# Transformer block with sparse and dilated attention and a gated feed-forward layer

A Trainium2 kernel in Tile, and a series of changes to it. Each change is traced through the code, then its result is given.

`plan` lists the weight units in the order of use, and `load_to` brings each into a `raw` tile by DMA on `sp`. Every half-unit before the quads becomes a job, each quad makes 14 and each down block one: ScalarE writes a rounded copy into `wh` and VectorE the remainder into `wl` (into kept slots in the last phase), and, except in `w1_unit`, `mm3` or `mm` issues three matmuls on TensorE from the two parts. `next_half` keeps this splitting up to four jobs ahead of the matmuls and runs the functions that `later` has delayed, while `side_hook` weaves attention steps between the matmuls. The feed-forward part treats gate and up weights and the two token halves as a two by two block product with seven multiplications, and adds the down projection into `hs`. Each engine issues in the written order, and the tracked tile dependencies make engines wait for one another.

## The inputs

The reference program's inputs, by name, type and shape:

~~~text
x: float32 [1, 512, 2048]
norm1_g: float32 [1, 2048]
w_in: float32 [1, 2048, 5656]
cmp_pe_k: float32 [1, 32, 128]
cmp_w1_k: float32 [1, 4096, 256]
cmp_w2_k: float32 [1, 256, 128]
cmp_pe_v: float32 [1, 32, 128]
cmp_w1_v: float32 [1, 4096, 256]
cmp_w2_v: float32 [1, 256, 128]
grp_norm_a: float32 [1, 1024]
grp_norm_b: float32 [1, 1024]
w_out: float32 [1, 2048, 2048]
norm2_g: float32 [1, 2048]
w_gate: float32 [1, 2048, 5632]
w_up: float32 [1, 2048, 5632]
w_down: float32 [1, 5632, 2048]
final_g: float32 [2048]
~~~

## The kernel

This version passes the check below. Parts that the changes do not touch are left out, as marked.

~~~python
import math
from collections import deque
from contextlib import ExitStack
import numpy as np
import concourse.bass as bass
import concourse.tile as tile
from concourse import mybir
from concourse._compat import with_exitstack
F32 = mybir.dt.float32
F32R = mybir.dt.float32r
AF = mybir.ActivationFunctionType
OP = mybir.AluOpType
S = 512
D = 2048
KB = D // 128
HD = 128
NH = 8
FF = 5632
FB = FF // 128
PH = 4
NPH = FB // PH
PASS2 = tuple(8 * b + a for a in range(8) for b in range(2))
EPS = 1e-6
BIG = 1e30
TWO = 1
AHEAD = (1, 2)
CLOSE = (1, 2, 3, 4)
OFF_QA, OFF_KA, OFF_VA, OFF_QB = 0, 1024, 2048, 3072
OFF_KC, OFF_VC, OFF_KS, OFF_VS, OFF_KW, OFF_VW, OFF_G = 4096, 4352, 4608, 4864, 5120, 5376, 5632
SM_G1, SM_G2, SM_GF, SM_GA, SM_GB, SM_PK, SM_PV = 0, 16, 32, 48, 56, 64, 96
NSM = 128
NCMP = 31
MH, ML, WH, WL = 32, 32, 16, 16
W1_AFTER = {"ks": (0, 0), "kw": (3, 3), "vs": (3, 3), "vw": (2, 2)}
def plan():
    p = [("c", u) for u in range(8)]
    n = 0
    for name in ("ks", "kw", "vs", "vw"):
        for half in range(2):
            p.append(("in", name, 0, half))
            for _ in range(W1_AFTER[name][half]):
                p.append(("w1", n))
                n += 1
    for j in range(NH):
        if j == 4:
            for name in ("ks", "kw", "vs", "vw"):
                for half in range(2):
                    p.append(("in", name, 1, half))
        for name in ("qb", "qa", "ka", "va"):
            for half in range(2):
                p.append(("in", name, j, half))
    for half in (1, 0):
        p += [("out", nb, half) for nb in (range(KB) if half else PASS2)]
    p += [("quad", f, q) for f in range(FB) for q in range(4)]
    return p
IN_OFF = {"ks": OFF_KS, "kw": OFF_KW, "vs": OFF_VS, "vw": OFF_VW, "qb": OFF_QB, "qa": OFF_QA,
          "ka": OFF_KA, "va": OFF_VA}
@with_exitstack
def block_kernel(ctx: ExitStack, tc: tile.TileContext, xt, wst, wdn, smalls, wg, w2c, bias, ident_in, out):
    nc = tc.nc
    ctx.enter_context(tc.manual_schedule())
    units = plan()
    pe, act, dve, pool_e, sp = nc.tensor, nc.scalar, nc.vector, nc.gpsimd, nc.sync
    base = ctx.enter_context(tc.tile_pool(name="base", bufs=1))
    wp = ctx.enter_context(tc.tile_pool(name="wp", bufs=1))
    ps = ctx.enter_context(tc.tile_pool(name="ps", bufs=1, space=bass.MemoryType.PSUM))
    def placed(pool, n, at, **kw):
        return pool.tile([128, n + 64], F32R, **kw)[:, at:at + n]
    sm = base.tile([128, NSM], F32, name="sm")
    ident = base.tile([128, 128], F32, name="ident")
    ones = base.tile([128, 128], F32, name="ones")
    slot = {x: base.tile([128, KB * S + 64], F32R, name="a" + x) for x in "hl"}
    ah = slot["h"][:, MH:MH + KB * S].rearrange("p (a b) -> p a b", b=S)
    al = slot["l"][:, ML:ML + KB * S].rearrange("p (a b) -> p a b", b=S)
    dve.memset(ones, 1.0)
    act.activation(ident[:, :1], ones[:, :1], AF.Copy)
    warm = ps.tile([128, 512], F32, tag="misc", name="warm")
    for _ in range(12):
        pe.matmul(warm[:, :128], ones, ones, start=True, stop=True)
    raws = {}
    state = {"dma": 0, "split": 0}
    LA = 4
    def load_to(n):
        while state["dma"] < min(n, len(units)):
            u = state["dma"]
            t = wp.tile([128, 1024], F32, tag="raw", name="raw", bufs=LA)
            for k in range(2 if u < TWO else 1):
                c = slice(512 * k, 512 * k + 512) if u < TWO else slice(0, 1024)
                sp.dma_start(t[:, c], wst[u][:, c])
            raws[u] = t
            state["dma"] += 1
# ... lines 92 to 95 left out
    def wsplit(even):
        return (placed(wp, 512, MH if even else WH, tag="wh", name="wh", bufs=5),
                placed(wp, 512, ML if even else WL, tag="wl", name="wl", bufs=5))
    class Job:
        def __init__(self, src, prep=None, post=None, load=None, dst=None, even=False):
            self.src, self.prep, self.post, self.load, self.dst, self.even = src, prep, post, load, dst, even
        def first(self):
            if self.load:
                self.load()
            if self.prep:
                self.prep()
            self.h, self.l = self.dst() if self.dst else wsplit(self.even)
            act.activation(self.h, self.src(), AF.Copy)
        def second(self):
            dve.tensor_tensor(self.l, self.src(), self.h.bitcast(F32), op=OP.subtract)
            if self.post:
                self.post()
    def half_of(u, k):
        return lambda: raws[u][:, 512 * k:512 * k + 512]
    for u, d in enumerate(units):
        if d[0] != "quad":
            for k in range(2):
                jobs.append(Job(half_of(u, k), load=lambda u=u: load_to(u + 1), even=True))
    n_plain = len(jobs)
    total = n_plain + 14 * FB + KB * NPH
    def split_to(n):
        while state["split"] < min(n + 1, len(jobs)):
            i = state["split"]
            jobs[i].first()
            if i:
                jobs[i - 1].second()
            state["split"] += 1
            if state["split"] == total:
                jobs[i].second()
    def mm3(o, wh, wl, mh, ml, start, stop):
        pe.matmul(o, wh, mh, start=start, stop=False)
        pe.matmul(o, wh, ml, start=False, stop=False)
        pe.matmul(o, wl, mh, start=False, stop=stop)
    pos = {"half": 0}
    side_hook = [lambda: None]
    def next_half():
        i = pos["half"]
        pos["half"] += 1
        split_to(i + (AHEAD[i] if i < len(AHEAD) else 3 if i < len(jobs) - KB - 1 else 4))
        if i < n_plain:
            load_to(i // 2 + LA)
        while lag and lag[0][0] <= i:
            lag.popleft()[1]()
        j = jobs[i]
        return j.h, j.l
    def later(n, f):
        i = len(lag)
        while i and lag[i - 1][0] > pos["half"] + n:
            i -= 1
        lag.insert(i, (pos["half"] + n, f))
    def flush():
        while lag:
            lag.popleft()[1]()
    def run_unit(subs):
        for k in range(0, len(subs), 4):
            h, l = next_half()
            for s in range(4):
                o, mh, ml, st, sp_ = subs[k + s]
                mm3(o, h[:, 128 * s:128 * s + 128], l[:, 128 * s:128 * s + 128], mh, ml, st, sp_)
                if s % 2:
                    side_hook[0]()
    class Rsqrt:
        def __init__(self, cols, width, eps=None):
            nt = len(cols)
            p = ps.tile([128, 512], F32, tag="misc", name="prs")
# ... lines 166 to 168 left out
            rs = base.tile([128, 8, 8], F32, tag="rs", name="rs", bufs=2)
            self.v, self.y, self.z = v, y, z = rs[:, 0, :nt], rs[:, 1, :nt], rs[:, 2, :nt]
            if eps is None:
                dve.tensor_scalar(v, p[:, :32 * nt:32], 1.0 / width, EPS, op0=OP.mult, op1=OP.add)
            else:
                dve.scalar_tensor_tensor(v, p[:, :32 * nt:32], 1.0 / width, eps, op0=OP.mult, op1=OP.add)
            act.activation(y, v, AF.Sqrt)
            dve.reciprocal(y, y)
            dve.scalar_tensor_tensor(z, y, -0.5, v, op0=OP.mult, op1=OP.mult)
            dve.tensor_tensor(z, z, y, op=OP.mult)
            dve.scalar_tensor_tensor(y, z, 1.5, y, op0=OP.add, op1=OP.mult)
        def invert(self):
            dve.tensor_tensor(self.z, self.v, self.y, op=OP.mult)
            dve.tensor_scalar(self.v, self.v, EPS, None, op0=OP.mult)
    class Spread:
        def __init__(self, col):
            self.n = col.shape[-1]
            self.r = base.tile([128, 512], F32, tag="r", name="r", bufs=1)
            for t in range(self.n):
                dve.tensor_scalar(self.r[:, 128 * t:128 * t + 128], ident, col[:, t:t + 1], None, op0=OP.mult)
        def __call__(self, copy=True, tag="misc", bufs=1):
            pb = ps.tile([128, 512], F32, tag=tag, name="prb", bufs=bufs)
            for t in range(self.n):
                c = slice(128 * t, 128 * t + 128)
                pe.matmul(pb[:, c], ones, self.r[:, c], start=True, stop=True)
            if not copy:
                return pb
            act.activation(self.r[:, :128 * self.n], pb[:, :128 * self.n], AF.Copy)
            return self.r
    def tokens(*accs):
        return [[a[:, 128 * t:128 * t + 128] for a in accs] for t in range(accs[0].shape[-1] // 128)]
    def split_act(i, src, gain):
        act.activation(ah[:, i, :], src, AF.Copy, scale=gain)
        dve.scalar_tensor_tensor(al[:, i, :], src, gain, ah[:, i, :].bitcast(F32), op0=OP.mult,
                                 op1=OP.subtract)
    attn = ExitStack()
    ap_ = attn.enter_context(tc.tile_pool(name="attn", bufs=1))
    osb = ap_.tile([128, KB, S], F32, name="osb")
    gates = ap_.tile([128, 4, 32], F32, name="gates")[:, :, :24]
    kc = ap_.tile([128, 64], F32, name="kc")
    acc = ap_.tile([128, 2, S], F32, name="acc")
    cmp_ = ExitStack()
    cp = cmp_.enter_context(tc.tile_pool(name="cmp", bufs=1))
    kvs = cp.tile([128, 2, 2, 16, 2, 2, 32], F32R, name="kvs")
    wgt = cp.tile([128, KB, 24], F32, name="wgt")
    wgs = cp.tile([128, KB, 2, 24], F32R, name="wgs")
# ... lines 215 to 218 left out
    def tmp(name="tmp"):
        return ap_.tile([128, S], F32, tag="tmp", name=name, bufs=3)
    sp.dma_start(sm, smalls)
    xc = {}
    def load_x(k):
        t = tmp("xc")
        sp.dma_start(t, xt[k])
        xc[k] = t
# ... lines 227 to 229 left out
    pc = [ps.tile([128, 512], F32, tag=t, name="pc", bufs=2) for t in ("proj", "proj", "sc", "sc")]
    def square(k, x):
        t = acc[:, 0, :] if k == 0 else cp.tile([128, S], F32, tag="ku", name="xsq", bufs=2)
        act.activation(t, x, AF.Square)
        if k:
            dve.tensor_tensor(acc[:, 0, :], acc[:, 0, :], t, op=OP.add)
# ... lines 236 to 251 left out
    pg = ps.tile([128, 512], F32, tag="o", name="pg")
# ... lines 253 to 259 left out
    def kv_low():
        if pend:
            l, u, h = pend.pop()
            dve.tensor_tensor(l, u, h.bitcast(F32), op=OP.subtract)
    def kv_part(s, g, v):
# ... lines 265 to 269 left out
        u = cp.tile([128, S], F32, tag="ku", name="ku", bufs=2)
# ... lines 271 to 284 left out
    def task():
        (tasks.popleft() if tasks else kv_low)()
    side_hook[0] = task
    def gates_out():
        t = tmp()
        dve.tensor_tensor(t[:48, :], pg[:48, :], r1[:48, :], op=OP.mult)
        p = ps.tile([128, 4, 128], F32, tag="misc", name="pgt")
        for b in range(4):
            pe.transpose(p[:, b, :48], t[:48, 128 * b:128 * b + 128], ident[:48, :48])
        act.activation(gates, p[:, :, :24], AF.Copy)
        dve.tensor_tensor(gates, gates, p[:, :, 24:48], op=OP.add)
        act.activation(gates, gates, AF.Sigmoid)
    hid = {}
    def w1_unit(n):
        s, i = divmod(n, 8)
        if n == 0:
            hid[0] = ps.tile([128, 512], F32, tag="t", name="phid", bufs=2)
            hid[1] = ps.tile([128, 512], F32, tag="t", name="phid", bufs=2)
# ... lines 303 to 314 left out
    def compressed(s):
        pt = ps.tile([128, 512], F32, tag="misc", name="phidt")
# ... lines 317 to 330 left out
        p2 = ps.tile([128, 512], F32, tag="misc", name="pcmp")
# ... lines 332 to 344 left out
    def in_unit(p, half):
        run_unit([(p, ah[:, 8 * half + k, :], al[:, 8 * half + k, :], half == 0 and k == 0,
                   half == 1 and k == 7) for k in range(8)])
    def kvq(tag):
        return ap_ if tag[1] in "sw" else late["pool"]
    def evac(p, tag, scale=None, keep=False):
        t = tmp()
        if scale is None:
            dve.tensor_tensor(t, p, r1, op=OP.mult)
        else:
            dve.scalar_tensor_tensor(t, p, scale, r1, op0=OP.mult, op1=OP.mult)
        ph, pl = (MH, ML) if tag[0] == "k" else (WH, WL)
        h = placed(kvq(tag), S, ph, tag=tag + "h", name=tag + "h")
        l = placed(kvq(tag), S, pl, tag=tag + "l", name=tag + "l")
        act.activation(h, t, AF.Copy)
        dve.tensor_tensor(l, t, h.bitcast(F32), op=OP.subtract)
        return (h, l, t) if keep else (h, l)
    def evac_v(p):
        t = tmp()
        dve.tensor_tensor(t, p, r1, op=OP.mult)
        return t
    def v_turn(t, tag):
        p = ps.tile([128, 512], F32, tag="misc", name="pv")
        for b in range(4):
            pe.transpose(p[:, 128 * b:128 * b + 128], t[:, 128 * b:128 * b + 128], ident)
        h = placed(kvq(tag), S, WH, tag=tag + "h", name=tag + "h")
        l = placed(kvq(tag), S, WL, tag=tag + "l", name=tag + "l")
        act.activation(h, p, AF.Copy)
        dve.tensor_tensor(l, p, h.bitcast(F32), op=OP.subtract)
        return (h, l)
    SCALE = -1.0 / math.sqrt(HD)
    def load_bias(i):
        b = late["pool"].tile([128, 640], F32, tag="bias", name="bias", bufs=2)
        sp.dma_start(b, bias[i])
        return b
    class Att:
        def __init__(self, kind, q, k, v, bias_t, gate, o, first, last, done=None):
            self.kind, self.q, self.k, self.v, self.bias = kind, q, k, v, bias_t
            self.gate, self.o, self.first, self.last, self.done = gate, o, first, last, done
            self.e = {}
            self.s_steps = [self.cmp_s] if kind == "cmp" else [lambda: self.s([3]), lambda: self.s([2]),
                                                               lambda: self.s([1, 0])]
            self.t_steps = [self.cmp_t, self.cmp_pv] if kind == "cmp" else [
                lambda: self.t([3]), lambda: self.t([2]), lambda: self.t([1, 0]), self.pv]
        def scale_rows(self, e, den, t, guard):
            if guard:
                dve.tensor_scalar(den, den, 1e-30, None, op0=OP.max)
            dve.reciprocal(den, den)
            if self.gate is None:
                dve.tensor_scalar(e, e, den, None, op0=OP.mult)
            else:
                dve.tensor_scalar(e, e, den, gates[:, t, self.gate:self.gate + 1], op0=OP.mult, op1=OP.mult)
        def s(self, tiles):
            p = ps.tile([128, 512], F32, tag="sc", name="psc", bufs=2)
            e = late["pool"].tile([128, 128 * sum(t + 1 for t in tiles)], F32, tag=f"e{tiles[0]}", name="e")
            st = late["pool"].tile([128, 4], F32, tag="st", name="st", bufs=4)
# ... lines 401 to 421 left out
        def t(self, tiles):
            p = ps.tile([128, 512], F32, tag="t", name="pt", bufs=2)
# ... lines 424 to 437 left out
        def pv(self):
            vh, vl = self.v()
            if self.first:
                self.o["p"] = ps.tile([128, 512], F32, tag="o", name="po")
# ... lines 442 to 451 left out
        def cmp_s(self):
            p = ps.tile([128, 512], F32, tag="sc", name="psc", bufs=2)
            e = late["pool"].tile([128, 4, 32], F32, tag="ec", name="ec")
            e3 = late["e3"]
            st = late["pool"].tile([128, 16], F32, tag="stc", name="stc", bufs=2)
# ... lines 457 to 471 left out
        def cmp_t(self):
            p = ps.tile([128, 512], F32, tag="t", name="pt", bufs=2)
            for t in range(4):
                pe.transpose(p[:96, 128 * t:128 * t + 128], late["e3"][:, t, :, :], ident)
            src = p.rearrange("p (b q) -> p b q", q=128)
            act.activation(et_h[:96, 0:4, :], src[:96], AF.Copy)
            dve.tensor_tensor(et_h[64:96, 0:4, :], src[64:96], et_h[64:96, 0:4, :].bitcast(F32), op=OP.subtract)
        def cmp_pv(self):
            self.o["p"] = ps.tile([128, 512], F32, tag="o", name="po")
            pe.matmul(self.o["p"], self.v(), et_h[:96, 0:4, :], start=True, stop=False)
# ... lines 482 to 484 left out
    SLACK = 2
    def step():
        now[0] += 1
        for _ in range(2):
# ... lines 489 to 506 left out
            else:
                if cur["s"] is None and queue and len(cur["ready"]) == 0:
                    if isinstance(queue[0], Att):
                        cur["s"] = queue.popleft()
# ... lines 511 to 514 left out
                a = cur["s"]
                if a is not None:
                    t = cur["t"]
                    if t is not None and t.kind != "cmp" and a.kind != "cmp" and cur["ti"] <= cur["si"]:
                        continue
                    a.s_steps[cur["si"]]()
# ... lines 521 to 526 left out
    def idle():
        return not queue and cur["s"] is None and cur["t"] is None and not cur["ready"]
    class V:
        def __init__(self, x=None):
            self.x = x
        def ready(self):
            return self.x is not None
        def __call__(self):
            return self.x
    first_acc = {0: True, 1: True}
    def head_done(i, grp):
        def f(p):
            act.activation(osb[:, i, :], p, AF.Copy)
            a = acc[:, grp, :]
            if first_acc[grp]:
                act.activation(a, p, AF.Square)
                first_acc[grp] = False
            else:
                t = tmp("osq")
                act.activation(t, p, AF.Square)
                pool_e.tensor_tensor(a, a, t, op=OP.add)
        return f
    def proj_block(upto=None):
        return ps.tile([128, 512], F32, tag="proj", name="pp", bufs=2)
    kv = {}
    n1 = 0
    def kv_group(g, w1):
        nonlocal n1
        for name in ("ks", "kw", "vs", "vw"):
            p = proj_block()
            for half in range(2):
                in_unit(p, half)
                if w1:
                    if name == "ks" and half == 0:
                        gates_out()
                    if W1_AFTER[name][half]:
                        while tasks or pend:
                            task()
                    for _ in range(W1_AFTER[name][half]):
                        w1_unit(n1)
                        n1 += 1
# ... lines 568 to 577 left out
    late["pool"] = attn.enter_context(tc.tile_pool(name="attn2", bufs=1))
    et_h = placed(late["pool"], 13 * 128, MH, name="et_h").rearrange("p (a b) -> p a b", b=128)
    et_l = placed(late["pool"], 13 * 128, ML, name="et_l").rearrange("p (a b) -> p a b", b=128)
    late["e3"] = late["pool"].tile([128, 4, 3, 32], F32, name="ecs")
# ... lines 582 to 587 left out
    for j in range(NH):
# ... lines 589 to 598 left out
        queue.append(Att("cmp", q, kc[:, 32 * g:32 * g + 32],
                         V(et_h[:96, 7 + 3 * g, :]), bb, 3 * j, o, True, False))
        queue.append(Att("sel", q, kv["ks"], kv["vs"], bb, 3 * j + 1, o, False, False))
        queue.append(Att("win", q, kv["kw"], kv["vw"], bb, 3 * j + 2, o, False, True, head_done(8 + j, 1)))
        p = proj_block()
        for half in range(2):
# ... lines 605 to 611 left out
        queue.append(Att("dil", q, k, v, ba, None, {}, True, True, head_done(j, 0)))
        p = proj_block()
        for half in range(2):
            in_unit(p, half)
            if j == NH - 1 and half == 0:
                for i in range(8):
                    later(i // 2, lambda i=i: split_act(i, osb[:, 8 + i, :], sm[:, SM_GB + i:SM_GB + i + 1]))
        t = evac_v(p)
        queue.append(lambda t=t, v=v: setattr(v, "x", v_turn(t, "va")))
    base_u = units.index(("quad", 0, 0))
    dn_loads = deque((p, nb) for p in range(NPH - 1) for nb in range(KB))
    dn = {}
    def load_dn():
        if dn_loads:
            k = dn_loads.popleft()
            dn[k] = wp.tile([128, 512], F32, tag="rawd", name="rawd", bufs=2)
            sp.dma_start(dn[k], wdn[k[0], k[1]])
    fin = []
    def load_fin(n):
        while len(fin) < min(n, KB // 2):
            k = 2 * len(fin)
            fin.append(wp.tile([128, 1024], F32, tag="raw", name="fin", bufs=LA))
            sp.dma_start(fin[-1].rearrange("p (n c) -> p n c", n=2), wdn[NPH - 1, k:k + 2].rearrange("n p c -> p n c"))
    def quad_jobs(f, order):
        u = base_u + 4 * f
        def q(i, k):
            return raws[u + i][:, 512 * k:512 * k + 512]
        def comb(o, a, b, op):
            return lambda: dve.tensor_tensor(o(), a(), b(), op=op)
        def nxt(i):
            return lambda: load_to(u + 4 + i + 1)
        r = {}
        for k in range(2):
            A11, A21, A22, A12 = (lambda i=i, k=k: q(i, k) for i in range(4))
            if f == 0:
                def s1(A11=A11, A21=A21, A22=A22):
                    comb(A11, A11, A21, OP.subtract)()
                    comb(A21, A21, A22, OP.add)()
                r["P1", k] = Job(A11, load=nxt(-1))
                r["P5", k] = Job(A21, prep=s1)
                r["P7", k] = Job(A11)
                r["P4", k] = Job(A22)
            else:
                r["P1", k] = Job(A11)
                r["P7", k] = Job(A11, prep=comb(A11, A11, A21, OP.subtract))
                r["P4", k] = Job(A22, post=comb(A21, A21, A22, OP.add))
                r["P5", k] = Job(A21)
            r["P6", k] = Job(A22, prep=comb(A22, A22, A11, OP.subtract))
            r["P2", k] = Job(A12)
            r["P3", k] = Job(A12, prep=comb(A12, A12, A22, OP.subtract))
        if f + 1 < FB:
            if f == 0:
                r["P6", 1].post = nxt(1)
                r["P3", 1].post = nxt(3)
            else:
                r["P6", 1].post = nxt(0)
                r["P5", 1].post = nxt(1)
                r["P3", 1].post = nxt(3)
        else:
            r["P6", 1].post = lambda: load_fin(1)
            r["P5", 1].post = lambda: load_fin(2)
            r["P3", 1].post = lambda: load_fin(LA)
        r["P1", 0].even = f in (1, 2) or f % 8 == 5
        return [r[p, k] for p in order for k in range(2)]
    ORDER0 = ("P1", "P5", "P2", "P7", "P4", "P6", "P3")
    ORDER = ("P1", "P7", "P4", "P6", "P5", "P2", "P3")
    def dn_job(p, nb):
        return Job(lambda: dn[p, nb], post=load_dn)
    def kept(nb):
        def f():
            t, n = ("", nb) if nb < 8 else ("B11" if nb < 12 else "T1", nb % 4)
            return tuple(slot[t + x][:, at + 512 * n:at + 512 * n + 512] for x, at in (("h", WH), ("l", WL)))
        return f
    sched = []
    for f in range(FB):
        qj = quad_jobs(f, ORDER if f else ORDER0)
        p = f // PH - 1
        nb = 0
        for i, name in enumerate(ORDER if f else ORDER0):
            sched.append(("q", f, name))
            jobs += qj[2 * i:2 * i + 2]
            if f and f % PH == 0 and i:
                for _ in range(3 if i < 5 else 4):
                    if nb < KB:
# ... lines 696 to 698 left out
    for nb in range(KB):
        jobs.append(Job(lambda nb=nb: fin[nb // 2][:, 512 * (nb % 2):512 * (nb % 2) + 512], dst=kept(nb),
                        post=(lambda nb=nb: load_fin(nb // 2 + LA + 1)) if nb % 2 else None))
    load_dn()
    load_dn()
    def out_unit(half, tag="proj"):
        p = ps.tile([128, 512], F32, tag=tag, name="pab", bufs=2)
        c = 8 - 8 * half
        run_unit([(p, ah[:, c + k, :], al[:, c + k, :], k == 0, k == 7) for k in range(8)])
        return p
    rest = {}
    def close_attention():
        side_hook[0] = lambda: None
        def norms():
            r = rest["r"] = Rsqrt(tokens(acc[:, 0, :]) + tokens(acc[:, 1, :]), NH * HD)
            r.invert()
        def turn_a():
            rest["a"] = Spread(rest["r"].z[:, :4])
        def turn_q():
            r = rest["r"]
            rest["a"] = rest["a"](False, "o")
            dve.tensor_tensor(r.z[:, 4:], r.y[:, 4:], r.z[:, :4], op=OP.mult)
            rest["q"] = Spread(r.z[:, 4:])
        def close():
            rest["q"] = rest["q"]()
            attn.close()
            ffn = rest["ffn"] = ctx.enter_context(tc.tile_pool(name="ffn", bufs=1))
            for name in ("B11", "T1", "B21", "T4"):
                for x in "hl":
                    slot[name + x] = ffn.tile([128, 2048 + 64], F32R, name=name + x)
                term[name] = tuple(slot[name + x][:, at:at + 2048].rearrange("p (a b) -> p a b", b=256)
                                   for x, at in (("h", MH), ("l", ML)))
            rest["hs"] = ffn.tile([128, KB, S], F32, name="hs")
# ... lines 732 to 739 left out
    def last_steps():
        step()
        if idle():
            close_attention()
    def add_b(nb, p):
        h = rest["hs"][:, nb, :]
        dve.tensor_tensor(h, h, rest["a"], op=OP.mult)
        dve.tensor_tensor(p, p, rest["q"], op=OP.mult)
        dve.tensor_tensor(h, h, p, op=OP.add)
    side_hook[0] = last_steps
    term = {}
    pab = []
    for nb in range(KB):
        while "hs" not in rest and (nb == 4 and not idle() or nb == 2 and (queue or cur["s"])):
            step()
        p = out_unit(1, ("proj", "sc", "t")[nb // 2 % 3])
        if "hs" in rest:
            later(0, lambda nb=nb, p=p: add_b(nb, p))
        else:
            pab.append((nb, p))
# ... lines 760 to 762 left out
    def ft(name="ft"):
        return ffn.tile([128, S], F32, tag="ft", name=name, bufs=2)
    sacc = ft("sacc")
    LO, HI = slice(0, 256), slice(256, 512)
    def gain2(nb):
        return sm[:, SM_G2 + nb:SM_G2 + nb + 1]
    def high(name, n, src, gain=1.0):
        act.activation(term[name][0][:, n, :], src, AF.Copy, scale=gain)
    def low(name, n, src, gain=None):
        h, l = (a[:, n, :] for a in term[name])
        if gain is None:
            dve.tensor_tensor(l, src, h.bitcast(F32), op=OP.subtract)
        else:
            dve.scalar_tensor_tensor(l, src, gain, h.bitcast(F32), op0=OP.mult, op1=OP.subtract)
    def terms(nb):
        h, k, n = hs[:, nb, :], hs[:, nb % 8, :], nb % 8
        g, gk = gain2(nb), gain2(nb % 8)
        sq = ps.tile([128, S], F32, tag="sc", name="sq", bufs=2)
        t = ps.tile([128, S], F32, tag="t", name="tm", bufs=2)
        def stt(o, a, b, op):
            dve.scalar_tensor_tensor(o, a, b, t[:, LO] if op != OP.bypass else t[:, HI], op0=OP.mult, op1=op)
        def sums():
            if nb:
                dve.tensor_tensor(sacc, sacc, sq, op=OP.add)
        def squares():
            act.activation(sq if nb else sacc, h, AF.Square)
        if nb < 8:
            def s1():
                dve.tensor_tensor(t[:, LO], h[:, HI], h[:, LO], op=OP.subtract)
                squares()
                high("B11", n, h[:, LO], g)
                high("T1", n, t[:, LO], g)
            def s2():
                sums()
                low("B11", n, h[:, LO], g)
                low("T1", n, t[:, LO], g)
            return [s1, s2]
        def s1():
            squares()
            act.activation(t[:, LO], k[:, HI], AF.Copy, scale=gk)
            high("B21", n, h[:, LO], g)
        def s2():
            dve.scalar_tensor_tensor(t[:, LO], h[:, HI], g, t[:, LO], op0=OP.mult, op1=OP.subtract)
            sums()
            low("B21", n, h[:, LO], g)
            high("T3", n, t[:, LO])
        def s3():
            dve.scalar_tensor_tensor(t[:, HI], k[:, LO], gk, t[:, LO], op0=OP.mult, op1=OP.add)
            low("T3", n, t[:, LO])
            high("T2", n, t[:, HI])
        def s4():
            dve.scalar_tensor_tensor(t[:, LO], h[:, LO], g, t[:, HI], op0=OP.mult, op1=OP.subtract)
            low("T2", n, t[:, HI])
            high("T4", n, t[:, LO])
        def s5():
            low("T4", n, t[:, LO])
        return [s1, s2, s3, s4, s5]
    for i in range(KB):
        nb = PASS2[i]
        p = out_unit(0)
        later(0, lambda nb=nb, p=p: dve.tensor_tensor(hs[:, nb, :], hs[:, nb, :], p, op=OP.add))
        for i, f in enumerate(terms(nb)):
            later(i + 1, f)
    for n in range(8):
        later(4 + n, lambda n=n: high("B22", n, hs[:, 8 + n, HI], gain2(8 + n)))
        later(5 + n, lambda n=n: low("B22", n, hs[:, 8 + n, HI], gain2(8 + n)))
    OPERAND = {"P1": "B11", "P2": "B21", "P3": "B22", "P4": "T4", "P5": "T1", "P6": "T2", "P7": "T3"}
    banks = {n: ps.tile([128, 512], F32, tag=t, name=n, bufs=2)
             for n, t in (("P1", "proj"), ("P7", "proj"), ("P4", "sc"), ("P6", "sc"), ("P3", "t"))}
    banks["P5"] = ps.tile([128, 512], F32, tag="o", name="P5")
    dbanks = {}
    st = {}
    def product(f, name):
        key = {"P2": "P1", "P3": "P5" if f else "P3"}.get(name, name)
        if key == name:
            st[key] = banks[name]
        p = st[key][:, :256]
        th, tl = term[OPERAND[name]]
        for k in range(2):
            h, l = next_half()
            for s in range(4):
                mm(p, h[:, 128 * s:128 * s + 128], l[:, 128 * s:128 * s + 128], th[:, 4 * k + s, :],
                   tl[:, 4 * k + s, :], key == name and k == 0 and s == 0, k == 1 and s == 3)
    def mm(o, wh, wl, mh, ml, start, stop):
        pe.matmul(o, wh, mh, start=start, stop=False, skip_group_check=True)
        pe.matmul(o, wh, ml, start=False, stop=False, skip_group_check=True)
        pe.matmul(o, wl, mh, start=False, stop=stop, skip_group_check=True)
    def finish(f, g, u, c):
        g, u = g[:, c], u[:, c]
        h, l = ah[:, 12 + f % PH, c], al[:, 12 + f % PH, c]
        act.activation(g, g, AF.Silu)
        def up():
            dve.tensor_tensor(u, u, g, op=OP.mult)
            act.activation(h, u, AF.Copy)
        n = 0 if c == LO else 1
        later(n, up)
        later(n + 1, lambda: dve.tensor_tensor(l, u, h.bitcast(F32), op=OP.subtract))
    def after(f, name):
        def x(k):
            return st[k][:, :256]
        def add(o, a, b):
            dve.tensor_tensor(o, a, b, op=OP.add)
        g, u = st.get("g"), st.get("u")
        if name == "P1":
            st["g"] = ft()
            st["u"] = ft() if f else None
            act.activation(st["g"][:, LO], x("P1"), AF.Copy)
        elif name == "P6":
            add(g[:, HI], g[:, LO], x("P6"))
            add(u[:, LO], g[:, HI], x("P7"))
            if not f:
                dve.tensor_tensor(g[:, LO], x("P1"), st["r2"][:, LO], op=OP.mult)
                add(u[:, HI], u[:, LO], x("P5"))
                add(u[:, LO], u[:, LO], x("P4"))
                add(g[:, HI], g[:, HI], x("P5"))
        elif name == "P5":
            add(u[:, HI], u[:, LO], x("P5"))
            add(u[:, LO], u[:, LO], x("P4"))
        elif name == "P2":
            dve.tensor_tensor(g[:, LO], x("P1"), st["r2"][:, LO], op=OP.mult)
            if f == FB - 1:
                finish(f, g, u, LO)
        elif name == "P3":
            add(g[:, HI], g[:, HI], x("P5" if f else "P3"))
            dve.tensor_tensor(g[:, HI], g[:, HI], st["r2"][:, HI], op=OP.mult)
            finish(f, g, u, HI if f == FB - 1 else slice(0, 512))
    def down(ph, nb):
        n = nb % (3 if ph else 2)
        if n not in dbanks:
            dbanks[n] = banks["P3"] if not n else (ps.tile([128, 512], F32, tag="t", name="pd", bufs=2) if n == 1 else
                                                ps.tile([128, 512], F32, tag="misc", name="pd"))
        p = dbanks[n]
        h, l = next_half()
        for i in range(PH):
            mm3(p, h[:, 128 * i:128 * i + 128], l[:, 128 * i:128 * i + 128], ah[:, 12 + i, :], al[:, 12 + i, :],
                i == 0, i == PH - 1)
        def add():
            if not ph:
                dve.tensor_tensor(hs[:, nb, :], hs[:, nb, :], st["inv"], op=OP.mult)
            dve.tensor_tensor(hs[:, nb, :], hs[:, nb, :], p, op=OP.add)
        later(1, add)
    for kind, a, b in sched:
        if kind == "d":
# ... lines 906 to 909 left out
        if f == 0:
            if name == "P7":
                r = st["rs2"] = Rsqrt(tokens(sacc), D, rab.v[:, :4])
                r.invert()
                dve.tensor_tensor(r.z, r.z, rab.y[:, :4], op=OP.mult)
            if name == "P6":
                st["inv"] = Spread(st["rs2"].z)(False)
                st["r2"] = Spread(st["rs2"].y)(tag="t", bufs=2)
                st["u"] = ft()
            if name in ("P1", "P6", "P3"):
                later(0 if name == "P1" else 1, lambda name=name: after(0, name))
        elif name in ("P1", "P6", "P5", "P2", "P3"):
            later({(FB - 1, "P2"): 0, (FB - 1, "P3"): 3}.get((f, name), 1), lambda f=f, name=name: after(f, name))
    def last():
        todo = deque()
        sacc = ft("sacc")
        sqt = ft("sqt")
        eps = st["rs2"].v
        w = {}
        sq = deque()
        def scaled(r, nb, n, th):
            h = hs[:, nb:nb + n, (LO, HI)[th]]
            dve.tensor_tensor(h, h, r[:, None, :256].to_broadcast([128, n, 256]), op=OP.mult)
            sp.dma_start(out[th, :, nb:nb + n, :], h)
        def square(nb, th):
            c = (LO, HI)[th]
            h = hs[:, nb, c]
            if nb == 0:
                act.activation(sacc[:, c], h, AF.Square)
            else:
                t = sqt[:, (LO, HI)[nb % 2]]
                act.activation(t, h, AF.Square)
                if nb < KB - 1:
                    (dve if nb > 12 else pool_e).tensor_tensor(sacc[:, c], sacc[:, c], t, op=OP.add)
            act.activation(h, h, AF.Copy, scale=sm[:, SM_GF + nb:SM_GF + nb + 1])
        r = None
        for th in range(2):
            c = (LO, HI)[th]
            for nb in range(KB):
                p = ps.tile([128, 512], F32, tag=("proj", "sc", "t")[nb % 3], name="pl", bufs=2)
                if not th:
                    w[nb] = next_half()
                wh, wl = w[nb]
                for i in range(PH):
                    mm3(p[:, :256], wh[:, 128 * i:128 * i + 128], wl[:, 128 * i:128 * i + 128],
                        ah[:, 12 + i, c], al[:, 12 + i, c], i == 0, i == PH - 1)
                if th and nb == 3:
                    r = Rsqrt(tokens(sacc[:, LO], sqt[:, HI]), D, eps[:, :2])
                h = hs[:, nb, c]
                for _ in range((1, 0, 2)[(2, 4).index(nb) + 1 if th and nb in (2, 4) else 0]):
                    if sq:
                        square(*sq.popleft())
                dve.tensor_tensor(h, h, p[:, :256], op=OP.add)
                sq.append((nb, th))
                if th and nb == 4:
                    r = Spread(r.y)
                if th and nb == 5:
                    r = r()
                    todo.extend((r, k, 2, 0) for k in range(0, KB, 2))
                if todo:
                    scaled(*todo.popleft())
        while sq:
            square(*sq.popleft())
        r = Rsqrt(tokens(sacc[:, HI], sqt[:, HI]), D, eps[:, 2:])
        r = Spread(r.y)(False)
        for k, n in ((0, 2), (2, 2), (4, 4), (8, 4), (12, 4)):
            scaled(r, k, n, 1)
    flush()
    last()
def _constants():
    ident = np.eye(128, dtype=np.float32)
    slopes = 2.0 ** (-8.0 * np.arange(1, 17) / 16.0)
# ... lines 982 to 994 left out
def _layout(a):
# ... lines 996 to 1002 left out
    def cols(w, c, half):
        return w[1024 * half:1024 * half + 1024, c:c + 128].reshape(8, 128, 128).transpose(1, 0, 2)
    for i, u in enumerate(units):
        if u[0] == "c":
            b = w_in[256 * u[1]:256 * u[1] + 256, OFF_KC:OFF_KC + 512].reshape(2, 128, 512).transpose(1, 0, 2)
        elif u[0] == "w1":
            s, n = divmod(u[1], 8)
            b = w1[s][512 * n:512 * n + 512].reshape(4, 128, 256).transpose(1, 0, 2)
        elif u[0] == "in":
            b = cols(w_in, IN_OFF[u[1]] + 128 * u[2], u[3])
        elif u[0] == "out":
            b = cols(w_out, 128 * u[1], u[2])
        else:
            b = cols((w_gate, w_up)[u[2] in (1, 2)], 128 * u[1], u[2] > 1)
        wst[i] = b.reshape(128, 1024)
    wdn = np.ascontiguousarray(w_down.reshape(NPH, PH, 128, KB, 128).transpose(0, 3, 2, 1, 4))
    wdn = wdn.reshape(NPH, KB, 128, 512)
    sm = np.zeros((128, NSM), np.float32)
    for off, k, n in ((SM_G1, "norm1_g", 16), (SM_G2, "norm2_g", 16), (SM_GF, "final_g", 16),
                      (SM_GA, "grp_norm_a", 8), (SM_GB, "grp_norm_b", 8)):
        sm[:, off:off + n] = np.asarray(a[k]).reshape(n, 128).T
    for off, k in ((SM_PK, "cmp_pe_k"), (SM_PV, "cmp_pe_v")):
        sm[:, off:off + 32] = np.asarray(a[k])[0].T
    wg = np.ascontiguousarray(w_in[:, OFF_G:OFF_G + 24].reshape(16, 128, 24).transpose(1, 0, 2))
    w2 = np.stack([np.asarray(a[k])[0].reshape(2, 128, 128) for k in ("cmp_w2_k", "cmp_w2_v")])
# ... lines 1028 to 1030 left out
_OUT = (2, 128, KB, 256)
def kernel(**inputs):
# ... lines 1033 to 1038 left out
    for name, a in laid.items():
        arrays[f"in_{name}_dram"] = a
        args.append(nc.dram_tensor(f"in_{name}_dram", a.shape, mybir.dt.from_np(a.dtype),
                                   kind="ExternalInput").ap())
    args.append(nc.dram_tensor("out_0_dram", _OUT, F32, kind="ExternalOutput").ap())
# ... lines 1044 to 1050 left out
~~~

## The check

Each version is built for the chip and then run in the instruction-level simulator with its race detector on. The run must end, and the outputs must be finite and agree with the reference within bounds. A version can fail by a data race (a PSUM bank conflict among them), a semaphore race, a deadlock, NaN or inf, wrong values, a read of memory that it has not written, or a refusal by the build. The simulator fills memory that was never written with NaN and refuses most reads of bytes that still belong to an earlier tile. Tile gives a tile its slot at its first write; tiles of one tag take their slots in the order in which the code first writes them, while other ready work may be reordered; a deadlock over slots is found when the kernel is built.

## Change 1, to the kernel above

~~~diff
--- before.py
+++ after.py
@@ -853,10 +853,10 @@
         act.activation(g, g, AF.Silu)
         def up():
             dve.tensor_tensor(u, u, g, op=OP.mult)
-            act.activation(h, u, AF.Copy)
+            act.activation(h, u, AF.Copy, scale=-1.0)
         n = 0 if c == LO else 1
         later(n, up)
-        later(n + 1, lambda: dve.tensor_tensor(l, u, h.bitcast(F32), op=OP.subtract))
+        later(n + 1, lambda: dve.scalar_tensor_tensor(l, u, -1.0, h.bitcast(F32), op0=OP.mult, op1=OP.subtract))
     def after(f, name):
         def x(k):
             return st[k][:, :256]
~~~

The change makes `finish` store the negative of `u` in `h` and form `l` as minus `u` minus `h`. Two things are to be checked: whether `h` and `l` together still add up to one consistent split of the same value, and whether the sign they carry in `ah` and `al` is the one that the additions to `hs` after `down` and in `last` need.

`up` multiplies `u` by `g`, which already went through `act.activation(g, g, AF.Silu)`. `act.activation(h, u, AF.Copy, scale=-1.0)` then writes minus `u`, rounded, and one half-unit later `scalar_tensor_tensor` writes `u` times -1.0 minus `h` into `l`. Both read the same `u`, so `h` plus `l` is one consistent split, of minus `u`.

For the sign, `after` forms `u[:, LO]` as P1 plus P6 plus P7 plus P4, and `u[:, HI]` as P1 plus P6 plus P7 plus P5. With A11 the first gate block, A21 and A22 the up blocks and T4 equal to B21 minus T2, the A11 terms cancel and plus the up projection remains.

`down` multiplies `ah[:, 12 + i, :]` by unchanged weights and its `add` ends in `dve.tensor_tensor(hs[:, nb, :], hs[:, nb, :], p, op=OP.add)`. `last` has `dve.tensor_tensor(h, h, p[:, :256], op=OP.add)`. In all 11 phases the feed-forward term is therefore subtracted from the residual stream, and the output has wrong values.

Verdict: it gives wrong values.

Result: the version gave wrong values.

~~~text
output 0 (1, 512, 2048): relative error 1.543e+00 (under 2e-2 is asked for); farthest at (0, 221, 1779): 25.75336456298828 for -42.94059753417969
~~~

## Change 2, to the kernel above

This one passes the check and is taken as given; a later change starts from it.

~~~diff
--- before.py
+++ after.py
@@ -79,7 +79,7 @@
         pe.matmul(warm[:, :128], ones, ones, start=True, stop=True)
     raws = {}
     state = {"dma": 0, "split": 0}
-    LA = 4
+    LA = 5
     def load_to(n):
         while state["dma"] < min(n, len(units)):
             u = state["dma"]
~~~

## Change 3, on top of change 2

~~~diff
--- before.py
+++ after.py
@@ -636,45 +636,47 @@
         u = base_u + 4 * f
         def q(i, k):
             return raws[u + i][:, 512 * k:512 * k + 512]
-        def comb(o, a, b, op):
-            return lambda: dve.tensor_tensor(o(), a(), b(), op=op)
-        def nxt(i):
-            return lambda: load_to(u + 4 + i + 1)
+        def plus(o, x):
+            return lambda: pool_e.dma_start(o(), x(), accum_op=OP.add)
+        def here(o, x):
+            return lambda: dve.tensor_tensor(o(), o(), x(), op=OP.add)
+        def load(i):
+            if f + 1 < FB:
+                return lambda: load_to(u + 4 + i + 1)
+            return lambda: load_fin((1, 2, 3, LA)[i])
+        def both(*fs):
+            def go():
+                for g in fs:
+                    g()
+            return go
         r = {}
         for k in range(2):
             A11, A21, A22, A12 = (lambda i=i, k=k: q(i, k) for i in range(4))
-            if f == 0:
-                def s1(A11=A11, A21=A21, A22=A22):
-                    comb(A11, A11, A21, OP.subtract)()
-                    comb(A21, A21, A22, OP.add)()
-                r["P1", k] = Job(A11, load=nxt(-1))
-                r["P5", k] = Job(A21, prep=s1)
-                r["P7", k] = Job(A11)
-                r["P4", k] = Job(A22)
+            r["P1", k] = Job(A11)
+            r["P4", k] = Job(A22)
+            r["P7", k] = Job(A11)
+            r["P5", k] = Job(A21)
+            r["P6", k] = Job(A22)
+            r["P2", k] = Job(A12)
+            r["P3", k] = Job(A22)
+            if f:
+                r["P1", k].post = plus(A11, A21)
+                r["P4", k].post = plus(A21, A22)
+                r["P7", k].post = plus(A22, A11)
+                r["P6", k].post = plus(A22, A12)
             else:
-                r["P1", k] = Job(A11)
-                r["P7", k] = Job(A11, prep=comb(A11, A11, A21, OP.subtract))
-                r["P4", k] = Job(A22, post=comb(A21, A21, A22, OP.add))
-                r["P5", k] = Job(A21)
-            r["P6", k] = Job(A22, prep=comb(A22, A22, A11, OP.subtract))
-            r["P2", k] = Job(A12)
-            r["P3", k] = Job(A12, prep=comb(A12, A12, A22, OP.subtract))
-        if f + 1 < FB:
-            if f == 0:
-                r["P6", 1].post = nxt(1)
-                r["P3", 1].post = nxt(3)
-            else:
-                r["P6", 1].post = nxt(0)
-                r["P5", 1].post = nxt(1)
-                r["P3", 1].post = nxt(3)
-        else:
-            r["P6", 1].post = lambda: load_fin(1)
-            r["P5", 1].post = lambda: load_fin(2)
-            r["P3", 1].post = lambda: load_fin(LA)
+                if not k:
+                    r["P1", k].load = load(-1)
+                r["P5", k].prep = both(here(A11, A21), here(A21, A22))
+                r["P6", k].prep = here(A22, A11)
+                r["P3", k].prep = here(A22, A12)
+        for name, k, i in (("P4", 1, 0), ("P6", f == 0, 1), ("P6", 1, 2), ("P3", 1, 3)):
+            j = r[name, k]
+            j.post = both(j.post, load(i)) if j.post else load(i)
         r["P1", 0].even = f in (1, 2) or f % 8 == 5
         return [r[p, k] for p in order for k in range(2)]
     ORDER0 = ("P1", "P5", "P2", "P7", "P4", "P6", "P3")
-    ORDER = ("P1", "P7", "P4", "P6", "P5", "P2", "P3")
+    ORDER = ("P1", "P4", "P7", "P5", "P6", "P2", "P3")
     def dn_job(p, nb):
         return Job(lambda: dn[p, nb], post=load_dn)
     def kept(nb):
@@ -788,7 +790,7 @@
             act.activation(sq if nb else sacc, h, AF.Square)
         if nb < 8:
             def s1():
-                dve.tensor_tensor(t[:, LO], h[:, HI], h[:, LO], op=OP.subtract)
+                dve.tensor_tensor(t[:, LO], h[:, LO], h[:, HI], op=OP.subtract)
                 squares()
                 high("B11", n, h[:, LO], g)
                 high("T1", n, t[:, LO], g)
@@ -832,8 +834,10 @@
     banks["P5"] = ps.tile([128, 512], F32, tag="o", name="P5")
     dbanks = {}
     st = {}
+    def own(f):
+        return f == 0 or f % PH > 0
     def product(f, name):
-        key = {"P2": "P1", "P3": "P5" if f else "P3"}.get(name, name)
+        key = {"P2": "P1", "P3": "P3" if own(f) else "P5"}.get(name, name)
         if key == name:
             st[key] = banks[name]
         p = st[key][:, :256]
@@ -853,37 +857,37 @@
         act.activation(g, g, AF.Silu)
         def up():
             dve.tensor_tensor(u, u, g, op=OP.mult)
-            act.activation(h, u, AF.Copy)
+            act.activation(h, u, AF.Copy, scale=-1.0)
         n = 0 if c == LO else 1
         later(n, up)
-        later(n + 1, lambda: dve.tensor_tensor(l, u, h.bitcast(F32), op=OP.subtract))
+        later(n + 1, lambda: dve.scalar_tensor_tensor(l, u, -1.0, h.bitcast(F32), op0=OP.mult, op1=OP.subtract))
     def after(f, name):
         def x(k):
             return st[k][:, :256]
         def add(o, a, b):
             dve.tensor_tensor(o, a, b, op=OP.add)
+        def sub(o, a, b):
+            dve.tensor_tensor(o, a, b, op=OP.subtract)
         g, u = st.get("g"), st.get("u")
         if name == "P1":
             st["g"] = ft()
             st["u"] = ft() if f else None
             act.activation(st["g"][:, LO], x("P1"), AF.Copy)
         elif name == "P6":
-            add(g[:, HI], g[:, LO], x("P6"))
+            sub(g[:, HI], g[:, LO], x("P6"))
             add(u[:, LO], g[:, HI], x("P7"))
+            add(u[:, HI], u[:, LO], x("P5"))
+            sub(u[:, LO], u[:, LO], x("P4"))
+            if own(f):
+                add(g[:, HI], g[:, HI], x("P5"))
             if not f:
                 dve.tensor_tensor(g[:, LO], x("P1"), st["r2"][:, LO], op=OP.mult)
-                add(u[:, HI], u[:, LO], x("P5"))
-                add(u[:, LO], u[:, LO], x("P4"))
-                add(g[:, HI], g[:, HI], x("P5"))
-        elif name == "P5":
-            add(u[:, HI], u[:, LO], x("P5"))
-            add(u[:, LO], u[:, LO], x("P4"))
         elif name == "P2":
             dve.tensor_tensor(g[:, LO], x("P1"), st["r2"][:, LO], op=OP.mult)
             if f == FB - 1:
                 finish(f, g, u, LO)
         elif name == "P3":
-            add(g[:, HI], g[:, HI], x("P5" if f else "P3"))
+            add(g[:, HI], g[:, HI], x("P3" if own(f) else "P5"))
             dve.tensor_tensor(g[:, HI], g[:, HI], st["r2"][:, HI], op=OP.mult)
             finish(f, g, u, HI if f == FB - 1 else slice(0, 512))
     def down(ph, nb):
@@ -918,7 +922,7 @@
                 st["u"] = ft()
             if name in ("P1", "P6", "P3"):
                 later(0 if name == "P1" else 1, lambda name=name: after(0, name))
-        elif name in ("P1", "P6", "P5", "P2", "P3"):
+        elif name in ("P1", "P6", "P2", "P3"):
             later({(FB - 1, "P2"): 0, (FB - 1, "P3"): 3}.get((f, name), 1), lambda f=f, name=name: after(f, name))
     def last():
         todo = deque()
~~~

The change forms the later quad weight combinations by accumulating DMAs from `pool_e`, reorders the products, flips several signs and gives `P3` its own bank where `own(f)` holds. Two things are to be checked: whether each `raws` operand holds the intended sum when a job or accumulation reads it, and whether the signs of `T1`, `P4`, `P6` and `finish` combine to the original result.

`split_to` runs `jobs[i].first()` and then `jobs[i - 1].second()`, and a `post` follows both reads of its own half `k`. For `f` above 0, the `post` of P1 turns A11 into A11+A21, that of P4 turns A21 into A21+A22, that of P7 then turns A22 into A11+A21+A22, and that of P6 adds A12. So P7 splits A11+A21, P5 A21+A22, P6 A11+A21+A22 and P3 all four; P1, P4 and P2 see plain blocks. For `f` 0, `here` forms the same sums in each `prep`. The accumulating DMAs go out from `pool_e`, and tracked dependencies hold readers until they land. Each load for the next quad comes at a `post` behind the last access of the slot it takes: the spare one at P4, those of A11 and A21 at P6, and that of A12 at P3.

T1 is B11-B12; T3 = B22-B12, T2 = B11+T3 and T4 = B21-T2 stay. `g[:, HI]` is P1-P6+P5+P3, which reduces to A11·B12+A12·B22. Where `own(f)` is false, in the quads whose `down` jobs use the bank of P3, P3 accumulates in the bank of P5, after the reads for P6. `u[:, HI]`, P1-P6+P7+P5, is -(A21·B12+A22·B22); `u[:, LO]`, P1-P6+P7-P4, is -(A21·B11+A22·B21). `finish` negates `u` once, which restores the sign.

Verdict: it passes the check.

Result: the version passed the check.

## Change 4, on top of change 3

~~~diff
--- before.py
+++ after.py
@@ -138,7 +138,7 @@
         pos["half"] += 1
         split_to(i + (AHEAD[i] if i < len(AHEAD) else 3 if i < len(jobs) - KB - 1 else 4))
         if i < n_plain:
-            load_to(i // 2 + LA)
+            load_to(i // 2 + 4)
         while lag and lag[0][0] <= i:
             lag.popleft()[1]()
         j = jobs[i]
@@ -676,7 +676,7 @@
         r["P1", 0].even = f in (1, 2) or f % 8 == 5
         return [r[p, k] for p in order for k in range(2)]
     ORDER0 = ("P1", "P5", "P2", "P7", "P4", "P6", "P3")
-    ORDER = ("P1", "P4", "P7", "P5", "P6", "P2", "P3")
+    ORDER = ("P1", "P7", "P4", "P6", "P5", "P2", "P3")
     def dn_job(p, nb):
         return Job(lambda: dn[p, nb], post=load_dn)
     def kept(nb):
~~~

The change fixes the plain-unit prefetch at `i // 2 + 4` and sets `ORDER` to P1, P7, P4, P6, P5, P2, P3. Two things are to be checked: whether `A22` holds the value `P4` needs when its job and its `post` read it, given the `post` of `P7`, and whether `st["P5"]` holds the current product when `after` reads it for `P6`.

The `post` of P7, `plus(A22, A11)`, now precedes both reads by P4, so P4 splits A11+A21+A22 and its `post` adds that to A21. P6 also precedes P5, so `after` for P6 reads a `st["P5"]` bank that lacks the complete current product. Both places give wrong values, but the build meets a circle over `raw` slots before any value exists.

In `f` 4, the first quad with `dn` jobs, three follow each product from P7 to P5. The second `post` of P6 issues the load of unit `u` + 6. The five slots hold A21, A22, A12, `u` + 4 and `u` + 5. A21 is released only by P5; A12 and A22 need P2 and P3.

The jobs run P6, `dn` 6, 7, 8, then P5. The load for `dn` 8 comes from the `post` of `dn` 6, behind the waiting load on `sp`. ScalarE, a strict FIFO in the Trainium skill's TensorE page, waits there before P5's splits. So A21 stays held, the load never gets a slot, and the kernel deadlocks.

Verdict: it deadlocks.

Result: the version deadlocked.

~~~text
DeadlockException: Deadlock detected!
Tile raw_8846 (needed by I-8847, InstDMACopy from kernel.py::89) is waiting for a slot of tag 'raw' (without tag= or offset=, a tile's tag is its name) of pool 'wp' (bufs=5); all of that tag's slots are held by raw_8456, raw_8476, raw_8579, raw_8748, raw_8827.
If the tiles on a line above must be live at the same time, raise bufs= for their tag or give some of them another tag.
  line 1048, in kernel: with tile.TileContext(nc) as tc:
~~~

## Change 5, to the kernel above

~~~diff
--- before.py
+++ after.py
@@ -788,7 +788,7 @@
             act.activation(sq if nb else sacc, h, AF.Square)
         if nb < 8:
             def s1():
-                dve.tensor_tensor(t[:, LO], h[:, HI], h[:, LO], op=OP.subtract)
+                dve.tensor_tensor(t[:, LO], h[:, LO], h[:, HI], op=OP.subtract)
                 squares()
                 high("B11", n, h[:, LO], g)
                 high("T1", n, t[:, LO], g)
~~~

The change reverses the subtraction in `terms` that fills `t[:, LO]` for `nb` below 8, so that `T1` is built from the low half minus the high half. Two things are to be checked: whether the products using `T1` enter `g` and `u` in `after` with the sign the result needs, and whether `high` and `low` split the same `t[:, LO]` value.

In `terms`, `t[:, LO]` for `nb` below 8 now holds `h[:, LO]` minus `h[:, HI]`, so T1 is B11-B12. T3 is B22-B12 and T2 is B11 plus T3; neither is built from T1, so both keep their sign. `OPERAND` gives T1 only to P5, whose weight is A21+A22. `after` still has `add(u[:, HI], u[:, LO], x("P5"))` and adds P5 into `g[:, HI]` as well.

Those sums need P5 as (A21+A22)(B12-B11). Then P1+P6+P5+P3 reduces to A11·B12+A12·B22, and P1+P6+P7+P5 to A21·B12+A22·B22. With P5 negated, both fall short by 2(A21+A22)(B12-B11) in every `f`.

At the second place, `high("T1", n, t[:, LO], g)` and `low("T1", n, t[:, LO], g)` read the same `t[:, LO]` with the same gain, so the split faithfully carries the reversed value. The `LO` half uses no P5, so gate and up are wrong exactly for tokens 256 to 511, and the output has wrong values there.

Verdict: it gives wrong values.

Result: the version gave wrong values.

~~~text
output 0 (1, 512, 2048): relative error 9.988e-01 (under 2e-2 is asked for); farthest at (0, 288, 1158): 24.87095069885254 for -33.76890182495117
~~~
